# A change to a kernel

A Trainium2 kernel in Tile. Each change is traced through the code before it is run; then its result is given, and at the end why.

## The inputs

From the reference program:

~~~python
D_MODEL = 1024
BATCH = 1
SEQ = 128
DEPTH = 1
DEC_BATCH = 1
DEC_SEQ = 128
PAST_LEN = 128
GRID_W = 64
D_INNER = 2 * D_MODEL
HEAD_DIM = 64
N_HEADS = D_INNER // HEAD_DIM
N_GROUPS = 8
HEADS_PER_GROUP = N_HEADS // N_GROUPS
D_STATE = 128
SSM_CONV = 5
CHUNK = 128
D_XBC = D_INNER + 2 * N_GROUPS * D_STATE
D_CONF = D_MODEL
CONF_KERNEL = 31
N_EXPERTS = 32
TOP_K = 4
D_EXPERT = D_MODEL
SWIGLU_LIMIT = 7.0
SWIGLU_ALPHA = 1.702
D_IN_PROJ = D_INNER + D_XBC + 2 * N_HEADS + 2 * D_CONF + 2 * D_MODEL
EPS = 1e-6
kernel_name = "hybrid_ssd_conformer_moe_diffusion_step"
~~~

The reference program's inputs, by name, type and shape:

~~~text
x_prompt: float32 [1, 128, 1024]
x_sample: float32 [1, 128, 1024]
state_ssm: float32 [1, 1, 2, 32, 64, 128]
c: float32 [1, 1024]
c_ctx: float32 [1024]
w_ada: float32 [1, 1024, 6144]
b_ada: float32 [1, 6144]
norm_mix: float32 [1, 1024]
norm_ffn: float32 [1, 1024]
w_in: float32 [1, 1024, 10304]
ssm_conv_w: float32 [1, 5, 4096]
ssm_conv_b: float32 [1, 4096]
dt_bias: float32 [1, 2, 32]
a_log: float32 [1, 2, 32]
d_skip: float32 [1, 32]
ssm_norm_w: float32 [1, 2048]
w_ssd_out: float32 [1, 2048, 1024]
conf_dw_w: float32 [1, 31, 1024]
conf_dw_b: float32 [1, 1024]
conf_ln_w: float32 [1, 1024]
conf_ln_b: float32 [1, 1024]
w_conf_out: float32 [1, 1024, 1024]
b_conf_out: float32 [1, 1024]
b_gate: float32 [1, 2048]
w_o: float32 [1, 1024, 1024]
w_router: float32 [1, 1024, 32]
b_router: float32 [1, 32]
w_gu: float32 [1, 32, 1024, 2048]
b_gu: float32 [1, 32, 2048]
w_down: float32 [1, 32, 1024, 1024]
b_down: float32 [1, 32, 1024]
norm_final: float32 [1024]
~~~

## The kernel

This version passes the check below. Parts that the changes do not touch are left out, as marked.

~~~python
from contextlib import ExitStack
import numpy as np
import concourse.bass as bass
import concourse.tile as tile
from concourse import mybir
from concourse._compat import with_exitstack
F32 = mybir.dt.float32
F32R = mybir.dt.float32r
BF16 = mybir.dt.bfloat16
I32 = mybir.dt.int32
U32 = mybir.dt.uint32
AF = mybir.ActivationFunctionType
ALU = mybir.AluOpType
PSUM = bass.MemoryType.PSUM
P = 128
D = 1024
KC = D // P
T = 256
NG = 8
NE = 32
TOPK = 4
CAP = 64
OVER = 32
SPLIT_G = 1000
CONV_LAG = 4
EPS = 1e-6
_SEGS = [("conv_w", 160), ("conv_b", 32), ("dw_b", 8), ("ln_w", 8), ("ln_b", 8),
         ("b_conf", 8), ("b_gate", 16), ("ssm_nw", 16), ("norm_mix", 8), ("norm_ffn", 8),
         ("b_ada", 48), ("d_skip", 16), ("norm_final", 8)]
# ... lines 30 to 36 left out
IMW = 314
SEG0, SEG1, SEGSTEP = 15, 158, 79
NOUT = 286
@with_exitstack
def hybrid_step(ctx, tc, A):
    nc = tc.nc
    V, S, G, PE = nc.vector, nc.scalar, nc.gpsimd, nc.tensor
    con = ctx.enter_context(tc.tile_pool(name="con", bufs=1))
    wk = ctx.enter_context(tc.tile_pool(name="wk", bufs=1))
# ... lines 46 to 54 stand in the diff
    def bank(tag, name, bufs):
        return ps.tile([P, 512], F32, name=name, tag=tag, bufs=bufs)
    def piece(tag, name, src, shape, pool=None):
        t = (pool or big).tile(shape, F32, name=name, tag=tag)
        nc.sync.dma_start(t, src)
        return t
    cT = s1.tile([P, KC, 32], F32, name="cT", tag="m40", bufs=2)
    nc.sync.dma_start(cT, A["c_pack"])
    xn = keep.tile([P, KC, T], F32, name="xn", tag="xn", bufs=1)
    S.dma_start(xn, A["x_pack"])
    prm = con.tile([P, NPRM], F32, name="prm")
    S.dma_start(prm, A["prm"])
# ... lines 67 to 69 left out
    w_r = con.tile([P, KC, NE], F32, name="w_r")
    b_r = con.tile([1, NE], F32, name="b_r")
    def col(name, j, n=1):
        return prm[:, COL[name] + j:COL[name] + j + n]
    ada_w = A["w_ada"].rearrange("l (k p) n -> p (l k) n", p=P)
    nring = [0]
    def ring():
        t = f"r{nring[0] % 2}"
# ... lines 78 to 84 stand in the diff
            nc.sync.dma_start(t[:, k], ada_w[:, k, i * 512:(i + 1) * 512])
        return t
    jp = s1.tile([P, P], I32, name="jp", tag="bt", bufs=1)
    G.iota(jp, pattern=[[1, P]], base=0, channel_multiplier=-1)
    ident = con.tile([P, P], F32, name="ident")
    V.tensor_scalar(ident, jp, 0.0, None, op0=ALU.is_equal)
    m_ge = mc.tile([P, P], F32, name="m_ge")
    V.tensor_scalar(m_ge, jp, 0.0, None, op0=ALU.is_ge)
    m_le = mc.tile([P, P], F32, name="m_le")
    V.tensor_scalar(m_le, jp, 0.0, None, op0=ALU.is_le)
    r_gt = mc.tile([P, P], F32R, name="r_gt")
    V.tensor_scalar(r_gt, jp, 0.0, None, op0=ALU.is_gt)
    r_lt = mc.tile([P, P], F32R, name="r_lt")
    V.tensor_scalar(r_lt, jp, 0.0, None, op0=ALU.is_lt)
    iof = con.tile([P, CAP], F32, name="iof")
    G.iota(iof, pattern=[[1, CAP]], base=0, channel_multiplier=0, allow_small_or_imprecise_dtypes=True)
    ones = con.tile([P, P], F32, name="ones")
    V.memset(ones, 1.0)
    b_gt = con.tile([P, P], BF16, name="b_gt")
    V.tensor_scalar(b_gt, jp, 0.0, None, op0=ALU.is_gt)
    b_one = con.tile([P, P], BF16, name="b_one")
    V.memset(b_one, 1.0)
    sel3 = con.tile([96, NE], BF16, name="sel3")
    for i in range(3):
        V.tensor_copy(sel3[32 * i:32 * i + 32, :], ident[32 * i:32 * i + 32, 32 * i:32 * i + 32])
    m_cv = mc.tile([P, NE], F32, name="m_cv")
    for i in range(4):
        V.tensor_scalar(m_cv[32 * i:32 * i + 32, :], ident[32 * i:32 * i + 32, 32 * i:32 * i + 32], 0.5, None, op0=ALU.mult)
    mhalf = con.tile([P, 2], F32, name="mhalf")
    V.memset(mhalf, -0.5)
    selp = mc.tile([P, 2], F32, name="selp")
    V.tensor_add(selp, ident[:, 0:2], ident[:, 32:34])
    V.tensor_add(selp, selp, ident[:, 64:66])
    V.tensor_add(selp, selp, ident[:, 96:98])
    def rstd_of(sums, scale, eps, name, n=2):
        v = wk.tile([P, n], F32, name=name + "v", tag="rv", bufs=2)
        V.tensor_scalar(v, sums, scale, eps, op0=ALU.mult, op1=ALU.add)
        r = wk.tile([P, n], F32, name=name, tag="rr", bufs=2)
        G.tensor_tensor(r, v, mhalf[:, 0:n], ALU.pow)
        return r
    def bcast_rows(out, cols):
        for s in range(2):
            PE.transpose(out[:, s * P:(s + 1) * P], cols[:, s:s + 1].to_broadcast([P, P]), ident)
    def col_sums(out, sq, k, last):
        for s in range(2):
            PE.matmul(out[:, s:s + 1], sq[:, s * P:(s + 1) * P], ones[:, 0:1],
                      start=(k == 0 and s == 0), stop=last, skip_group_check=True)
    th = s1.tile([P, KC, 32], F32, name="th", tag="m41", bufs=2)
    S.activation(th, cT, AF.Tanh, scale=0.5)
    sc_ = mc.tile([P, KC, 32], F32, name="sc_")
    V.scalar_tensor_tensor(sc_, th, 1.0, cT, op0=ALU.add, op1=ALU.mult)
    V.tensor_scalar(sc_, sc_, 0.5, None, op0=ALU.mult)
    mod = con.tile([P, 48, 2], F32, name="mod")
    def do_ada(i, w):
        pm = bank("A", f"pm{i}", 2)
        for r in range(2):
            for j in range(4):
                PE.matmul(pm[32 * j:32 * j + 32, :], sc_[:, 4 * r + j, :], w[:, 4 * r + j, :],
                          start=(r == 0), stop=(r == 1), skip_group_check=True)
        sb = wk.tile([P, 512], F32, name=f"modr{i}", tag="modr", bufs=1)
        S.copy(sb, pm)
        pc = bank("D" if i < 4 else "E", f"pc{i}", 1)
        for b in range(4):
            PE.matmul(pc[:, 2 * b:2 * b + 2], sb[:, b * P:(b + 1) * P], selp, start=True, stop=True)
        V.tensor_tensor(mod[:, 4 * i:4 * i + 4, :], pc[:, 0:8].rearrange("p (b s) -> p b s", s=2),
                        col("b_ada", 4 * i, 4).unsqueeze(2).to_broadcast([P, 4, 2]), ALU.add)
    ada = {i: load_ada(i) for i in range(4)}
    nc.sync.dma_start(w_dt, A["w_dt"])
    nc.sync.dma_start(hcol, A["head_cols"])
    nc.sync.dma_start(w_cd, A["conv_pack"])
# ... lines 155 to 157 left out
    for k in range(KC):
        sq = wk.tile([P, T], F32, name=f"sqx{k}", tag="mj", bufs=2)
        S.activation(sq, xn[:, k, :], AF.Square)
        col_sums(st0, sq, k, k == KC - 1)
    r0 = rstd_of(st0[:, 0:2], 1.0 / D, EPS, "r0")
    rb0 = bank("E", "rb0", 1)
    bcast_rows(rb0, r0)
    for h in range(2):
        V.tensor_tensor(xn[:, 4 * h:4 * h + 4, :], xn[:, 4 * h:4 * h + 4, :],
                        rb0[:, None, 0:T].to_broadcast([P, 4, T]), ALU.mult)
    for i in range(2, 4):
        do_ada(i, ada[i])
    a1 = con.tile([P, KC, 2], F32, name="a1")
# ... lines 171 to 177 stand in the diff
            S.activation(hT[:, 0, k, sl], xn[:, k, sl], AF.Identity, scale=a1[:, k, s:s + 1], bias=mod[:, k, s:s + 1])
            V.tensor_scalar(xn[:, k, sl], xn[:, k, sl], a1[:, k, s:s + 1], mod[:, k, s:s + 1], op0=ALU.mult, op1=ALU.add)
        V.tensor_tensor(hT[:, 1, k, :], xn[:, k, :], hT[:, 0, k, :], ALU.subtract)
    AHEAD, BUFS = 3, 4
    staged = []
    nsplit = [0]
    def ahead(n):
        while len(staged) < n:
            w = next(blocks, None)
            if w is None:
                return
            m = w.shape[2]
            hi = stg.tile([P, KC, P], F32R, name=f"wh{nsplit[0]}", tag="whi", bufs=BUFS)
            lo = stg.tile([P, KC, P], F32R, name=f"wl{nsplit[0]}", tag="wlo", bufs=BUFS)
            S.copy(hi[:, :, 0:m], w)
# ... lines 193 to 195 left out
    def proj(out, hi_m, lo_m, first=True, last=True):
        ahead(1)
        hi, lo, n = staged.pop(0)
        ahead(AHEAD)
        for k in range(KC):
            PE.matmul(out, hi[:, k, 0:n], hi_m[:, k, :], start=first and k == 0, stop=False, skip_group_check=True)
        for k in range(KC):
            PE.matmul(out, hi[:, k, 0:n], lo_m[:, k, :], start=False, stop=False, skip_group_check=True)
        for k in range(KC):
            PE.matmul(out, lo[:, k, 0:n], hi_m[:, k, :], start=False, stop=last and k == KC - 1, skip_group_check=True)
    def proj_h(out):
        proj(out, hT[:, 0], hT[:, 1])
    w_in = A["w_in_pack"]
    w_cf = A["w_conf_out"].rearrange("l (k p) n -> p (l k) n", p=P)
    w_so = A["w_ssd_out"].rearrange("l (k p) n -> p (l k) n", p=P)
    w_o = A["w_o"].rearrange("l (k p) n -> p (l k) n", p=P)
    def weight_blocks():
        def load_in(i):
            return piece(ring(), f"win{i}", w_in[i], [P, KC, 512])
# ... lines 215 to 250 left out
    V.tensor_scalar(cw, col("conv_w", 0, 192), 0.5, None, op0=ALU.mult)
    bg = mc.tile([P, 16], F32, name="bg")
    V.tensor_scalar(bg, col("b_gate", 0, 16), 0.5, None, op0=ALU.mult)
    pdt = bank("A", "pdt", 2)
# ... lines 255 to 264 left out
    V.tensor_scalar(z_, u_, 2.0, None, op0=ALU.add)
# ... lines 266 to 271 left out
    for i in (17, 15, 13, 11, 9, 7, 5, 3):
        V.scalar_tensor_tensor(p_, p_, 1.0 / i, z2, op0=ALU.add, op1=ALU.mult)
    V.scalar_tensor_tensor(p_, p_, 1.0, z_, op0=ALU.add, op1=ALU.mult)
    V.tensor_scalar(x_, x_, 0.0, None, op0=ALU.max)
    dtc = s1.tile([64, 2, T], F32, name="dtc", tag="yo", bufs=1)
    V.scalar_tensor_tensor(dtc[:, 0, :], p_, 2.0, x_, op0=ALU.mult, op1=ALU.add)
# ... lines 278 to 280 left out
    for q in range(2):
        for s in range(2):
            PE.transpose(pv[:, q, s, :], dtc[:, q, s * P:(s + 1) * P], ident[0:64, 0:64])
# ... lines 284 to 286 left out
    S.copy(adt[:, 0], dtT[:, 1])
    V.tensor_tensor(adt[:, 1], dtT[:, 1], adt[:, 0], ALU.subtract)
    pcum = bank("E", "pcum", 1)
    PE.matmul(pcum[:, 0:32], m_ge, dtT[:, 1, 1, 0:32], start=True, stop=True)
    PE.matmul(pcum[:, 32:64], m_le, dtT[:, 1, 1, 32:64], start=True, stop=True)
    dec = mc.tile([P, 2, 32], F32, name="dec")
    S.activation(dec, pcum[:, 0:64].rearrange("p (d h) -> p d h", d=2), AF.Exp)
    cu = keep.tile([P, KC, NOUT], F32, name="cu", tag="cu")
# ... lines 295 to 301 stand in the diff
                S.dma_start(im[32 * h:32 * h + 32, :, b, :], ups[32 * b:32 * b + 32, 2 * c:2 * c + 2, h:h + IMW])
        return im, buf[:, 8 * IMW:]
    def conv_tile31(t, im, wst):
        wst = wst.rearrange("p (b j c) -> p b j c", b=4, j=8)
        V.tensor_tensor(wst.rearrange("p b j c -> p (b j) c"),
                        w_cd[:, 32 * t:32 * t + 32].unsqueeze(2).to_broadcast([P, 32, 32]),
                        m_cv[:, None, :].to_broadcast([P, 32, 32]), ALU.mult)
        yield
        pc = bank("C", f"pcv{t}", 2)
        for j in range(8):
            for b in range(4):
                PE.matmul(pc[32 * b:32 * b + 32, 0:NOUT], wst[:, b, j, :], im[:, t % 2, b, 4 * j:4 * j + NOUT],
                          start=(j == 0), stop=(j == 7), skip_group_check=True)
            if j == 3:
                yield
        S.activation(cu[:, t, :], pc[:, 0:NOUT], AF.Identity, bias=col("dw_b", t))
    def conv():
        for c in range(4):
# ... lines 320 to 323 left out
            im, w1 = loaded[c]
            w0 = s1.tile([P, 1024], F32, name=f"wst{c}", tag="xdt", bufs=1)
            gens = [conv_tile31(2 * c, im, w0), conv_tile31(2 * c + 1, im, w1)]
# ... lines 327 to 332 left out
    def glu(j):
        pg = bank("A", f"pglu{j}", 2)
        proj_h(pg[:, 0:T])
        yield
        proj_h(pg[:, T:2 * T])
        t = wk.tile([P, T], F32, name=f"gt{j}", tag="mj", bufs=2)
        S.activation(t, pg[:, T:2 * T], AF.Tanh, scale=0.5)
        up = ups[:, j, :]
        V.scalar_tensor_tensor(up[:, SEG0:SEG0 + P], t[:, 0:P], 1.0, pg[:, 0:P], op0=ALU.add, op1=ALU.mult)
        V.scalar_tensor_tensor(up[:, SEG1:SEG1 + 2 * SEGSTEP].rearrange("p (r c) -> p r c", r=2)[:, :, 0:64],
                               t[:, P:T].rearrange("p (r c) -> p r c", r=2), 1.0,
                               pg[:, P:T].rearrange("p (r c) -> p r c", r=2), op0=ALU.add, op1=ALU.mult)
        yield
# ... lines 346 to 352 stand in the diff
        pz = bank("A", f"pz{j}", 2)
        proj_h(pz[:, 0:T])
        yield
        proj_h(pz[:, T:2 * T])
        t = s1.tile([P, 512], F32, name=f"zt{j}", tag="ctan", bufs=2)
        S.activation(t, pz, AF.Tanh, scale=0.5)
        z = s1.tile([P, 2, T], F32, name=f"zs{j}", tag="zs", bufs=2)
        V.scalar_tensor_tensor(z.rearrange("p a b -> p (a b)"), t, 1.0, pz, op0=ALU.add, op1=ALU.mult)
        zs[j] = z
        yield
    def conv_tile(acc, i, src, t):
        src = src.rearrange("p (s l) -> p s l", s=2)
        S.activation(acc[:, i], src, AF.Identity, scale=cw[:, 64 + t:65 + t], bias=cw[:, 160 + t:161 + t])
        for k in (0, 1, 3, 4):
            o = k - 2
            a, b = max(0, -o), P - max(0, o)
            V.scalar_tensor_tensor(acc[:, i, :, a:b], src[:, :, a + o:b + o], cw[:, k * 32 + t:k * 32 + t + 1],
                                   acc[:, i, :, a:b], op0=ALU.mult, op1=ALU.add)
    def silu2(acc, name):
        th_ = s1.tile([P, 2, 2, P], F32, name=name + "t", tag="ctan", bufs=2)
        S.activation(th_, acc, AF.Tanh)
        o_ = s1.tile([P, 2, 2, P], F32, name=name, tag=name[:2], bufs=2)
        V.scalar_tensor_tensor(o_, th_, 1.0, acc, op0=ALU.add, op1=ALU.mult)
        return o_
    def xbc(g):
        out = []
        for name, tiles in (("xs", (2 * g, 2 * g + 1)), ("bc", (16 + g, 24 + g))):
            pp = bank("A", f"p{name}{g}", 2)
            acc = s1.tile([P, 2, 2, P], F32, name=f"{name}{g}a", tag="cacc", bufs=2)
            for i, t in enumerate(tiles):
                proj_h(pp[:, i * T:(i + 1) * T])
                conv_tile(acc, i, pp[:, i * T:(i + 1) * T], t)
                if i == 1:
                    out.append(silu2(acc, f"{name}{g}"))
                yield
        ssd_in[g] = out
    def ssd_group(g):
        xs, bc = ssd_in[g]
        h0 = s1.tile([P, 2, 256], F32, name=f"h0_{g}", tag="h0", bufs=2)
        S.dma_start(h0, A["state_pack"][g])
        ptx = bank("C", f"ptx{g}", 2)
        for s in range(2):
            for i in range(2):
                PE.transpose(ptx[:, s * 256 + i * P:s * 256 + (i + 1) * P], xs[:, i, s, :], ident)
# ... lines 397 to 399 left out
        V.tensor_tensor(xdt[:, 0], pxv, dtT[:, 0, :, c0:c0 + 4].unsqueeze(3).to_broadcast([P, 2, 4, 64]), ALU.mult)
# ... lines 401 to 409 left out
        gm = s1.tile([P, 2, 2, P], F32, name=f"gm{g}", tag="gm", bufs=1)
# ... lines 411 to 415 left out
        py = bank("D", f"py{g}", 1)
# ... lines 417 to 449 left out
        yo = s1.tile([P, 2, 4, 64], F32, name=f"yo{g}", tag="yo", bufs=1)
# ... lines 451 to 454 left out
        for t in range(2):
            for d in range(2):
                PE.matmul(pyv[:, t, 1, :], yo[:, d, 2 * t:2 * t + 2, :], ident, start=False, stop=(d == 1),
                          skip_group_check=True)
# ... lines 459 to 485 left out
    def layer_norm():
# ... lines 487 to 505 left out
        for k in range(KC):
            if k % 2 == 0:
                S.activation(xq[:, k:k + 2], xc[:, k:k + 2], AF.Square)
            col_sums(stv, xq[:, k, :], k, k == KC - 1)
        yield
        rl = rstd_of(stv[:, 0:2], 1.0 / D, EPS, "rl")
        rbl = bank("E", "rbl", 1)
        bcast_rows(rbl, rl)
        lnh = con.tile([P, 16], F32, name="lnh")
        V.tensor_scalar(lnh, col("ln_w", 0, 16), 0.5, None, op0=ALU.mult)
        xt2 = keep.tile([P, KC, T], F32, name="xt2", tag="cu")
        for k in range(0, KC, 2):
            two = xc[:, k:k + 2]
            V.tensor_tensor(two, two, rbl[:, None, 0:T].to_broadcast([P, 2, T]), ALU.mult)
# ... lines 520 to 522 left out
            V.scalar_tensor_tensor(two, xt2[:, k:k + 2], 1.0, two, op0=ALU.add, op1=ALU.mult)
            yield
    conv_q, ssd_q, ssd_in, loaded = [conv()], [], {}, {}
    def step(q, n):
        while n and q:
# ... lines 528 to 530 left out
            except StopIteration:
                q.pop(0)
# ... lines 533 to 538 left out
    for j in range(KC):
        for n, _ in enumerate(glu(j)):
# ... lines 541 to 543 left out
    for g in range(NG):
        for n, _ in enumerate(xbc(g)):
# ... lines 546 to 548 left out
                loaded[3] = conv_load(3)
        if g == 0:
            step(conv_q, 1000)
            alloc_late()
        ssd_q.append(ssd_group(g))
        if g % 2 == 0:
# ... lines 555 to 561 stand in the diff
            o = pg[:, i * T:(i + 1) * T]
            proj_h(o)
            S.activation(gt[:, j + i, :], o, AF.Tanh, scale=0.5, bias=bg[:, j + i:j + i + 1])
            yield
    ssd_q.append(layer_norm())
    for j in range(0, 16, 2):
        run(gates(j))
    step(ssd_q, 1000)
    phase.close()
    s2 = phase.enter_context(tc.tile_pool(name="s2", bufs=1))
# ... lines 572 to 574 left out
    for h in range(4):
        sl = slice(4 * h, 4 * h + 4)
        S.copy(yhi[:, sl], yT[:, sl])
        V.tensor_tensor(ylo[:, sl], yT[:, sl], yhi[:, sl], ALU.subtract)
    def split_conf():
        for k in range(0, KC, 2):
            S.copy(chl[:, 0, k:k + 2], xc[:, k:k + 2])
            V.tensor_tensor(chl[:, 1, k:k + 2], xc[:, k:k + 2], chl[:, 0, k:k + 2], ALU.subtract)
            yield
    bp = ctx.enter_context(tc.tile_pool(name="bp", bufs=1, side="right"))
    b3 = bp.tile([96, 2 * D], BF16, name="b3")
    def split_bias():
        for q in range(4):
            sl = slice(q * 512, (q + 1) * 512)
            f = s2.tile([NE, 512], F32, name=f"bf{q}", tag="bf", bufs=1)
            S.dma_start(f, A["b_gu"][0, :, sl])
            t = s2.tile([NE, 512], BF16, name=f"bt{q}", tag="bt", bufs=1)
            S.copy(b3[0:NE, sl], f)
            G.tensor_tensor(f, f, b3[0:NE, sl], ALU.subtract)
            yield
            S.copy(t, f)
            G.tensor_tensor(f, f, t, ALU.subtract)
# ... lines 597 to 603 stand in the diff
            o = po[:, i * T:(i + 1) * T]
            for hf in range(2):
                proj(o, yhi[:, 8 * hf:8 * hf + 8], ylo[:, 8 * hf:8 * hf + 8], first=hf == 0, last=hf == 1)
                if hf == 0:
                    yield
            V.scalar_tensor_tensor(om[:, j + i, :], gt[:, j + i, :], 1.0, o, op0=ALU.add, op1=ALU.mult)
            yield
    for j in range(0, 8, 2):
        run(ssd_out(j))
        if j == 0:
# ... lines 614 to 620 stand in the diff
        o = po[:, (j % 2) * T:(j % 2 + 1) * T]
        proj(o, chl[:, 0], chl[:, 1])
        mj = wk.tile([P, T], F32, name=f"m{j}", tag="mj", bufs=2)
        S.activation(mj, o, AF.Identity, bias=col("b_conf", j))
        V.scalar_tensor_tensor(mj, gt[:, 8 + j, :], 1.0, mj, op0=ALU.add, op1=ALU.mult)
        V.tensor_tensor(mj, mj, om[:, j, :], ALU.add)
        S.copy(mhl[:, 0, j, :], mj)
        V.tensor_tensor(mhl[:, 1, j, :], mj, mhl[:, 0, j, :], ALU.subtract)
    g1h = con.tile([P, KC, 2], F32, name="g1h")
    V.tensor_scalar(g1h, mod[:, 16:24, :], 0.5, None, op0=ALU.mult)
    a2 = con.tile([P, KC, 2], F32, name="a2")
    V.scalar_tensor_tensor(a2, mod[:, 32:40, :], 1.0,
                           col("norm_ffn", 0, 8).unsqueeze(2).to_broadcast([P, 8, 2]),
                           op0=ALU.add, op1=ALU.mult)
    xT = keep.tile([P, KC, T], F32, name="xT", tag="cu")
    S.dma_start(xT, A["x_pack"])
    lgb = con.tile([P, 2, NE], F32, name="lgb")
    plb = bank("E", "plb", 1)
    for s in range(2):
        o = plb[:, s * NE:(s + 1) * NE]
        for k in range(KC):
            PE.matmul(o, mod[:, 24 + k, s:s + 1].to_broadcast([P, P]), w_r[:, k, :], start=(k == 0), stop=False)
# ... lines 643 to 649 stand in the diff
            PE.transpose(pt[:, k * P:(k + 1) * P],
                         mod[:, 24 + 4 * (i % 2) + k, i // 2:i // 2 + 1].to_broadcast([P, P]), ident)
        S.copy(raw[:, 1, i // 2, (i % 2) * 512:(i % 2 + 1) * 512], pt)
    st2 = bank("E", "st2", 1)
    plg = bank("D", "plg", 1)
    for j in range(KC):
        if j % 2 == 0:
            po = bank("A", f"pwo{j}", 2)
        o = po[:, (j % 2) * T:(j % 2 + 1) * T]
        proj(o, mhl[:, 0], mhl[:, 1])
        for s in range(2):
            sl = slice(s * P, (s + 1) * P)
            V.scalar_tensor_tensor(xT[:, j, sl], o[:, sl], g1h[:, j, s:s + 1], xT[:, j, sl], op0=ALU.mult, op1=ALU.add)
            S.activation(h2T[:, j, sl], xT[:, j, sl], AF.Copy, scale=a2[:, j, s:s + 1])
        sq = wk.tile([P, T], F32, name=f"xsq{j}", tag="mj", bufs=2)
        S.activation(sq, xT[:, j, :], AF.Square)
        col_sums(st2, sq, j, j == 7)
        for s in range(2):
            PE.matmul(plg[:, s * NE:(s + 1) * NE], h2T[:, j, s * P:(s + 1) * P], w_r[:, j, :],
                      start=(j == 0 and s == 0), stop=(j == KC - 1), skip_group_check=True)
        if j % 2:
            pt = bank("C", f"pth{j}", 2)
            for s in range(2):
                for i in range(2):
                    PE.transpose(pt[:, (2 * s + i) * P:(2 * s + i + 1) * P], h2T[:, j - 1 + i, s * P:(s + 1) * P], ident)
            S.copy(raw[:, 0, :, (j - 1) * P:(j + 1) * P], pt.rearrange("p (s c) -> p s c", s=2))
    r2 = rstd_of(st2[:, 0:2], 1.0 / D, EPS, "r2")
# ... lines 677 to 707 stand in the diff
    PE.matmul(pp[:, NE:2 * NE], b_gt, sel[:, 1], start=True, stop=False)
# ... lines 709 to 740 stand in the diff
    w_gu, w_dn = A["w_gu"], A["w_down"]
    def load_expert(e):
        out = []
        for c in range(12):
            i = npc[0] % NSLOT
            npc[0] += 1
            if c < 8:
                t = mx[i].tile([P, 1, 2 * D], F32, name=f"gu{e}_{c}", tag="w")
                src = w_gu[0, e, c * P:(c + 1) * P, :].rearrange("(k p) n -> p k n", p=P)
            else:
                t = mx[i].tile([P, 2, D], F32, name=f"dn{e}_{c}", tag="w")
# ... lines 752 to 755 left out
    acc = keep.tile([P, 2, D], F32, name="acc", tag="xn", bufs=1)
    def start_acc():
        pct = bank("E", "pct", 1)
        cbT = sm.tile([NE, 2, P], F32, name="cbT")
        for s in range(2):
            PE.transpose(pct[0:NE, s * P:(s + 1) * P], comb[:, s], ident)
        V.tensor_copy(cbT, pct[0:NE, 0:2 * P].rearrange("e (s t) -> e s t", s=2))
        for s in range(2):
# ... lines 764 to 781 stand in the diff
        banks = [bank("AB"[par], f"{name}pgu{i}", 2) for i in range(2)]
        for k in range(KC):
            for i in range(2):
                for q in range(nq):
                    c0 = i * D + q * wd
                    PE.matmul(banks[i][m * q:m * q + m, 0:wd], xg[:, k, :], w[k][:, 0, c0:c0 + wd],
                              start=(k == 0), stop=False, skip_group_check=True)
        for i in range(2):
            for q in range(nq):
                c0 = i * D + q * wd
                PE.matmul(banks[i][m * q:m * q + m, 0:wd], sel3[:, e:e + 1].to_broadcast([96, m]), b3[:, c0:c0 + wd],
                          start=False, stop=True, skip_group_check=True)
        gm = sm.tile([P, 512], F32, name=name + "gm", tag="gm", bufs=2)[:, 0:wd]
        V.tensor_scalar(gm, banks[0][:, 0:wd], 7.0, None, op0=ALU.min)
        tg = sm.tile([P, 512], F32, name=name + "tg", tag="tg", bufs=1)[:, 0:wd]
        S.activation(tg, gm, AF.Tanh, scale=0.851)
        um = sm.tile([P, 512], F32, name=name + "um", tag="um", bufs=1)[:, 0:wd]
        V.tensor_scalar(um, banks[1][:, 0:wd], 7.0, -7.0, op0=ALU.min, op1=ALU.max)
        V.scalar_tensor_tensor(gm, tg, 1.0, gm, op0=ALU.add, op1=ALU.mult)
        V.scalar_tensor_tensor(gm, um, 1.0, gm, op0=ALU.add, op1=ALU.mult)
        return gm
    def slots_of(out, e, poss):
        for s in range(2):
            n, m = out[s].shape[1:]
            V.tensor_scalar(out[s], iof[:, None, 0:m].to_broadcast([P, n, m]), poss[s], half[:, s, e:e + 1],
                            op0=ALU.is_equal, op1=ALU.mult)
    def scatter_pair(e):
        sg = sm.tile([P, 2, 4, CAP], F32, name=f"sg{e}", tag="sg", bufs=1)
        for i in range(2):
            slots_of([sg[:, s, 1:3] if i else sg[:, s, 0:4:3] for s in range(2)], e + i,
                     [pos[:, s, e + i:e + i + 1] for s in range(2)])
        pst = bank("E", f"pst{e}", 1)
        for s in range(2):
            for q in range(2):
                PE.transpose(pst[:, (2 * s + q) * P:(2 * s + q + 1) * P],
                             sg[:, s, 2 * q:2 * q + 2].rearrange("p a c -> p (a c)"), ident)
        sT = sm.tile([P, 2, 2, P], F32, name=f"sT{e}", tag="sT", bufs=2)
        S.copy(sT, pst.rearrange("p (s q t) -> p s q t", s=2, q=2))
        return sT
    def expert_down(gm, w, name, m, ys, swap):
        nq = P // m
        wd = D // nq
        nb = wd // P
        pat = bank("E", name + "pat", 1)[:, 0:wd]
        for c in range(nb):
            PE.transpose(pat[:, c * P:(c + 1) * P], gm[:, c * P:(c + 1) * P], ident)
        aT = sm.tile([P, 512], F32, name=name + "aT", tag="aT", bufs=1)[:, 0:wd]
        S.copy(aT, pat)
        py = bank("D", name + "py", 1)
        for k in range(KC):
            a0 = (k % nb) * P + (k // nb) * m
            for q in range(nq):
# ... lines 834 to 841 stand in the diff
        sl = slice(q * wd, (q + 1) * wd)
        V.tensor_tensor(acc[:, s, sl], acc[:, s, sl], pc[:, 0:wd], ALU.add)
    def add_pair(sT, ys, name):
# ... lines 845 to 933 stand in the diff
        return np.ascontiguousarray(v.reshape(-1, P).T)
    w_in = a["w_in"][0]
    xo, bo, co, go, ao = 2048, 4096, 5120, 6208, 8256
    order = []
    for c in range(4):
        order += [(go + 256 * c, 256), (go + D + 256 * c, 256)]
    for q in range(4):
        for part in (2 * q, None, 2 * q + 1):
            if part is None:
                order.append((512 * q, 512))
            else:
                order += [(xo + 256 * part, 256), (bo + P * part, P), (co + P * part, P)]
# ... lines 946 to 948 left out
    prm = np.concatenate([
# ... lines 950 to 952 left out
        cols(np.repeat(a["d_skip"].reshape(-1), 64)), cols(a["norm_final"])], axis=1)
# ... lines 954 to 960 left out
    taps = np.zeros((32, D), np.float32)
    taps[:31] = a["conf_dw_w"].reshape(31, D)
    conv_pack = taps.reshape(8, 4, KC, 4, 32).transpose(1, 4, 2, 3, 0).reshape(P, 256)
    ins = {
# ... lines 965 to 970 left out
    for k in ("w_ada", "w_ssd_out", "w_conf_out", "w_o", "w_router", "b_router", "w_gu", "b_gu", "w_down", "b_down"):
        ins[k] = a[k]
    return {k: np.ascontiguousarray(v) for k, v in ins.items()}
_OUTS = {"o_prompt": (P, D), "o_sample": (P, D), "o_state": (NG, P, 512)}
def build(nc, ins):
    A = {k: nc.dram_tensor(f"in_{k}", v.shape, mybir.dt.from_np(v.dtype), kind="ExternalInput").ap()
         for k, v in ins.items()}
    for k, shape in _OUTS.items():
        A[k] = nc.dram_tensor(k, shape, F32, kind="ExternalOutput").ap()
    with tile.TileContext(nc, schedule_with_timeline_sim=True) as tc:
        hybrid_step(tc, A)
def kernel(**inputs):
    import concourse.bacc as _bacc
    from concourse.bass_utils import run_bass_kernel_spmd as _run
    ins = layout(inputs)
# ... lines 986 to 992 left out
~~~

## The check

Each version is built for the chip and then run in the instruction-level simulator with its race detector on. The run must end, and the outputs must be finite and agree with the reference within bounds. A version can fail by a data race, a semaphore race, a deadlock, NaN or inf, wrong values, a read of memory that it has not written, or a refusal by the build. The simulator fills memory that was never written with NaN and refuses most reads of bytes that still belong to an earlier tile. Tile gives a tile its slot at its first write; tiles of one tag take their slots in the order in which the code first writes them, while other ready work may be reordered; a deadlock over slots is found when the kernel is built. The race detector takes semaphore waits and drains, with what follows from them, as order. Queue order serves between TensorE's matmuls and transposes, except in the row-tile case below; on another engine it does not order a compute instruction's write after an earlier compute instruction's read, whatever the distance. It also counts as data races, when nothing orders them, two engines on one PSUM bank and 32-partition quadrant, reads included; two matmuls from different row tiles of one tiling mode into one bank and quadrant; and two Pool instructions in which different Q7 cores both read or both write the same 16 partitions, the cores being counted from each operand's start partition. A wait on an engine's compute instruction covers its earlier compute instructions. Most reads of SBUF or PSUM bytes last written under another tensor's name are refused, padding included.

## Change 1, to the kernel above

~~~diff
--- before.py
+++ after.py
@@ -46,9 +46,11 @@
     keep = ctx.enter_context(tc.tile_pool(name="keep", bufs=1))
     mixer = ctx.enter_context(ExitStack())
     mc = mixer.enter_context(tc.tile_pool(name="mc", bufs=1))
+    hpool = mixer.enter_context(tc.tile_pool(name="hpool", bufs=1))
+    stg = mixer.enter_context(tc.tile_pool(name="stg", bufs=1))
+    gpool = mixer.enter_context(tc.tile_pool(name="gpool", bufs=1))
     big = mixer.enter_context(tc.tile_pool(name="big", bufs=1))
-    stg = mixer.enter_context(tc.tile_pool(name="stg", bufs=1))
-    late_p = mixer.enter_context(tc.tile_pool(name="late", bufs=1))
+    ypool = mixer.enter_context(tc.tile_pool(name="ypool", bufs=1))
     phase = mixer.enter_context(ExitStack())
     s1 = phase.enter_context(tc.tile_pool(name="s1", bufs=1))
     ps = ctx.enter_context(tc.tile_pool(name="ps", bufs=1, space=PSUM))
@@ -78,7 +80,7 @@
         nring[0] += 1
         return t
     def load_ada(i):
-        pool, tag = (late_p, "gs" if i == 2 else "y") if i in (2, 3) else (big, ring())
+        pool, tag = {2: (gpool, "gs"), 3: (ypool, "y")}.get(i) or (big, ring())
         t = pool.tile([P, KC, 512], F32, name=f"ada{i}", tag=tag)
         for h in range(2 if i < 4 else 1):
             k = slice(4 * h, 4 * h + 4) if i < 4 else slice(0, KC)
@@ -171,7 +173,7 @@
     V.scalar_tensor_tensor(a1, mod[:, 8:16, :], 1.0,
                            col("norm_mix", 0, 8).unsqueeze(2).to_broadcast([P, 8, 2]),
                            op0=ALU.add, op1=ALU.mult)
-    hT = big.tile([P, 2, KC, T], F32R, name="hT", tag="hT")
+    hT = hpool.tile([P, 2, KC, T], F32R, name="hT", tag="hT")
     for k in range(KC):
         for s in range(2):
             sl = slice(s * P, (s + 1) * P)
@@ -295,7 +297,7 @@
     ups = keep.tile([P, KC, PADW], F32, name="ups", tag="xn", bufs=1)
     G.memset(ups, 0.0)
     def conv_load(c):
-        buf = late_p.tile([P, 2 * 4 * IMW + 1024], F32, name=f"im{c}", tag=("gs", "y")[c % 2])
+        buf = (gpool, ypool)[c % 2].tile([P, 2 * 4 * IMW + 1024], F32, name=f"im{c}", tag=("gs", "y")[c % 2])
         im = buf[:, 0:8 * IMW].rearrange("p (i b w) -> p i b w", i=2, b=4)
         for b in range(4):
             for h in range(4):
@@ -346,7 +348,7 @@
     yT = xc = None
     def alloc_late():
         nonlocal yT, xc
-        yT = late_p.tile([P, 16, T], F32, name="yT", tag="y")
+        yT = ypool.tile([P, 16, T], F32, name="yT", tag="y")
         xc = keep.tile([P, KC, T], F32, name="xc", tag="xn", bufs=1)
     zs = {}
     def zgate(j):
@@ -555,7 +557,7 @@
             run(zgate(2 * g))
             run(zgate(2 * g + 2))
         run(ada_unit(4 + g))
-    gt = late_p.tile([P, 16, T], F32, name="gates", tag="gs")
+    gt = gpool.tile([P, 16, T], F32, name="gates", tag="gs")
     def gates(j):
         pg = bank("A", f"pgt{j}", 2)
         for i in range(2):
@@ -597,7 +599,7 @@
             S.copy(b3[NE:2 * NE, sl], t)
             S.copy(b3[2 * NE:3 * NE, sl], f)
             yield
-    om = late_p.tile([P, KC, T], F32, name="om", tag="y")
+    om = ypool.tile([P, KC, T], F32, name="om", tag="y")
     def ssd_out(j):
         po = bank("A", f"pso{j}", 2)
         for i in range(2):
@@ -614,7 +616,7 @@
             ssd_q.append(split_conf())
             ssd_q.append(split_bias())
     step(ssd_q, 1000)
-    mhl = big.tile([P, 2, KC, T], F32R, name="mhl", tag="hT")
+    mhl = hpool.tile([P, 2, KC, T], F32R, name="mhl", tag="hT")
     for j in range(KC):
         if j % 2 == 0:
             po = bank("A", f"pcf{j}", 2)
@@ -643,7 +645,7 @@
         PE.matmul(o, ones[0:1, :], b_r, start=False, stop=True)
     V.tensor_copy(lgb, plb[:, 0:2 * NE].rearrange("p (s e) -> p s e", s=2))
     h2T = keep.tile([P, KC, T], F32, name="h2T", tag="xn", bufs=1)
-    raw = late_p.tile([P, 2, 2, D], F32, name="raw", tag="gs")
+    raw = gpool.tile([P, 2, 2, D], F32, name="raw", tag="gs")
     for i in range(4):
         pt = bank("C", f"psh{i}", 2)
         for k in range(4):
@@ -677,31 +679,21 @@
     lg = con.tile([P, 2, NE], F32, name="lg")
     for s in range(2):
         V.scalar_tensor_tensor(lg[:, s], plg[:, s * NE:(s + 1) * NE], r2[:, s:s + 1], lgb[:, s], op0=ALU.mult, op1=ALU.add)
-    phase.close()
-    hp = ctx.enter_context(tc.tile_pool(name="hp", bufs=1, side="right"))
-    h2 = hp.tile([P, 2, D], F32, name="h2")
-    for s in range(2):
-        for q in range(2):
-            sl = slice(q * 512, (q + 1) * 512)
-            V.scalar_tensor_tensor(h2[:, s, sl], raw[:, 0, s, sl], r2[:, s:s + 1], raw[:, 1, s, sl], op0=ALU.mult, op1=ALU.add)
-    mixer.close()
-    sm = ctx.enter_context(tc.tile_pool(name="sm", bufs=1))
-    b_dn = sm.tile([NE, D], F32, name="b_dn", tag="xg", bufs=2)
-    S.dma_start(b_dn, A["b_down"][0])
-    comb = sm.tile([P, 2, NE], F32, name="comb")
-    sel = sm.tile([P, 2, NE], BF16, name="sel")
+    half = con.tile([P, 2, NE], F32, name="half")
+    comb = con.tile([P, 2, NE], F32, name="comb")
+    sel = con.tile([P, 2, NE], BF16, name="sel")
     i32 = iof[:, 0:NE]
     top = []
     for s in range(2):
-        m8 = sm.tile([P, 8], F32, name=f"m8{s}")
+        m8 = con.tile([P, 8], F32, name=f"m8{s}")
         V.max(m8, lg[:, s])
-        ix = sm.tile([P, 8], U32, name=f"ix{s}")
+        ix = con.tile([P, 8], U32, name=f"ix{s}")
         V.max_index(ix, m8, lg[:, s])
-        ixf = sm.tile([P, 8], F32, name=f"ixf{s}")
+        ixf = con.tile([P, 8], F32, name=f"ixf{s}")
         V.tensor_copy(ixf, ix)
         V.tensor_scalar(sel[:, s], i32, ixf[:, 0:1], None, op0=ALU.is_equal)
         for j in range(1, TOPK):
-            V.scalar_tensor_tensor(sel[:, s], i32, ixf[:, j:j + 1], sel[:, s], op0=ALU.is_equal, op1=ALU.add)
+            last_sel = V.scalar_tensor_tensor(sel[:, s], i32, ixf[:, j:j + 1], sel[:, s], op0=ALU.is_equal, op1=ALU.add)
         top.append((m8, ixf))
     pp = bank("E", "pp", 1)
     PE.matmul(pp[:, 0:NE], b_gt, sel[:, 0], start=True, stop=True)
@@ -709,32 +701,46 @@
     PE.matmul(pp[:, NE:2 * NE], b_one, sel[:, 0], start=False, stop=True)
     PE.matmul(pp[:, 2 * NE:3 * NE], b_one, sel[:, 0], start=True, stop=False)
     PE.matmul(pp[:, 2 * NE:3 * NE], b_one, sel[:, 1], start=False, stop=True)
-    pos = sm.tile([P, 2, NE], F32, name="pos")
+    pos = con.tile([P, 2, NE], F32, name="pos")
     V.scalar_tensor_tensor(pos, pp[:, 0:2 * NE].rearrange("p (s e) -> p s e", s=2), 1.0, sel, op0=ALU.add, op1=ALU.mult)
     V.tensor_scalar(pos, pos, -1.0, None, op0=ALU.add)
     def combine():
         for s in range(2):
             m8, ixf = top[s]
-            ngm = sm.tile([P, 1], F32, name=f"ngm{s}")
+            ngm = con.tile([P, 1], F32, name=f"ngm{s}")
             V.tensor_scalar(ngm, m8[:, 0:1], -1.0, None, op0=ALU.mult)
-            pr = sm.tile([P, TOPK], F32, name=f"pr{s}")
-            tot = sm.tile([P, 1], F32, name=f"tot{s}")
+            pr = con.tile([P, TOPK], F32, name=f"pr{s}")
+            tot = con.tile([P, 1], F32, name=f"tot{s}")
             S.activation(pr, m8[:, 0:TOPK], AF.Exp, bias=ngm, accum_out=tot)
             V.reciprocal(tot, tot)
             V.tensor_scalar(pr, pr, tot, None, op0=ALU.mult)
-            tmp = sm.tile([P, NE], F32, name=f"tmp{s}")
+            tmp = con.tile([P, NE], F32, name=f"tmp{s}")
             V.tensor_scalar(comb[:, s], i32, ixf[:, 0:1], pr[:, 0:1], op0=ALU.is_equal, op1=ALU.mult)
             for j in range(1, TOPK):
                 V.tensor_scalar(tmp, i32, ixf[:, j:j + 1], pr[:, j:j + 1], op0=ALU.is_equal, op1=ALU.mult)
                 V.tensor_tensor(comb[:, s], comb[:, s], tmp, ALU.add)
         V.tensor_scalar(half, comb, 0.5, None, op0=ALU.mult)
-    cnt = sm.tile([1, NE], F32, name="cnt")
+    cnt = con.tile([1, NE], F32, name="cnt")
     V.tensor_scalar(cnt, pp[0:1, 2 * NE:3 * NE], float(CAP), None, op0=ALU.is_gt)
+    g1_0 = con.tile([P, 2, 2, CAP], F32, name="g1_0")
+    g1_ins = V.tensor_tensor(g1_0, iof[:, None, None, :].to_broadcast([P, 2, 2, CAP]),
+                             pos[:, :, 0:2].unsqueeze(3).to_broadcast([P, 2, 2, CAP]), ALU.is_equal)
     for i in range(CAP + OVER, T, OVER):
         V.scalar_tensor_tensor(cnt, pp[0:1, 2 * NE:3 * NE], float(i), cnt, op0=ALU.is_gt, op1=ALU.add)
-    nmore = sm.tile([1, NE], I32, name="nmore")
+    nmore = con.tile([1, NE], I32, name="nmore")
     V.tensor_copy(nmore, cnt)
-    half = sm.tile([P, 2, NE], F32, name="half")
+    phase.close()
+    hp = ctx.enter_context(tc.tile_pool(name="hp", bufs=1, side="right"))
+    h2 = hp.tile([P, 2, D], F32, name="h2")
+    for q, first in enumerate((last_sel, g1_ins)):
+        with tc.issue_after(first.ins):
+            for s in range(2):
+                sl = slice(q * 512, (q + 1) * 512)
+                V.scalar_tensor_tensor(h2[:, s, sl], raw[:, 0, s, sl], r2[:, s:s + 1], raw[:, 1, s, sl], op0=ALU.mult, op1=ALU.add)
+    mixer.close()
+    sm = ctx.enter_context(tc.tile_pool(name="sm", bufs=1))
+    b_dn = sm.tile([NE, D], F32, name="b_dn", tag="bdn", bufs=1)
+    S.dma_start(b_dn, A["b_down"][0])
     NSLOT = 16
     mx = [ctx.enter_context(tc.tile_pool(name=f"mx{i}", bufs=1, side="right")) for i in range(NSLOT)]
     npc = [0]
@@ -764,18 +770,21 @@
             for q in range(2):
                 pa = bank("C", f"pa{s}{q}", 2)
                 PE.matmul(pa, cbT[:, s, :], b_dn[:, q * 512:(q + 1) * 512], start=True, stop=True)
-                V.tensor_copy(acc[:, s, q * 512:(q + 1) * 512], pa)
+                sl = slice(q * 512, (q + 1) * 512)
+                V.tensor_tensor(acc[:, s, sl], acc[:, s, sl], pa, ALU.add)
     def gather(g1, n, name):
         xg = sm.tile([P, KC, 128], F32, name=name, tag="xg", bufs=2)
+        first = None
         for q in range(2):
             pgx = bank("C", f"{name}p{q}", 2)
             for k in range(4):
                 for s in range(2):
                     PE.matmul(pgx[:, k * n:(k + 1) * n], h2[:, s, (4 * q + k) * P:(4 * q + k + 1) * P], g1[:, s],
                               start=(s == 0), stop=(s == 1))
-            (S.copy if q else V.tensor_copy)(xg[:, 4 * q:4 * q + 4, 0:n],
-                                             pgx[:, 0:4 * n].rearrange("p (k c) -> p k c", k=4))
-        return xg
+            ins = (S.copy if q else V.tensor_copy)(xg[:, 4 * q:4 * q + 4, 0:n],
+                                                   pgx[:, 0:4 * n].rearrange("p (k c) -> p k c", k=4))
+            first = first or ins
+        return xg, first
     def expert_up(e, xg, w, par, name, m):
         nq = P // m
         wd = D // nq
@@ -834,8 +843,11 @@
                 c0 = (q ^ swap) * wd
                 PE.matmul(py[m * q:m * q + m, 0:wd], aT[:, a0:a0 + m], w[8 + k // 2][:, k % 2, c0:c0 + wd],
                           start=(k == 0), stop=(k == KC - 1), skip_group_check=True)
-        for q in range(nq):
-            S.copy(ys[q ^ swap][m * q:m * q + m, 0:wd], py[m * q:m * q + m, 0:wd])
+        if nq > 2:
+            S.copy(ys, py[:, 0:wd])
+        else:
+            for q in range(nq):
+                (V.tensor_copy if q % 2 else S.copy)(ys[q ^ swap][m * q:m * q + m, 0:wd], py[m * q:m * q + m, 0:wd])
     def add_out(sT, y, s, q, wd, name):
         pc = bank("C", f"{name}pc{s}{q}", 2)
         PE.matmul(pc[:, 0:wd], sT, y, start=True, stop=True)
@@ -845,89 +857,119 @@
         for s in range(2):
             for q in range(2):
                 add_out(sT[:, s, q, :], ys[q], s, q, 512, name)
-    def gather_pair(e):
-        g1 = sm.tile([P, 2, 2, CAP], F32, name=f"g1_{e}", tag="g1", bufs=1)
-        V.tensor_tensor(g1, iof[:, None, None, :].to_broadcast([P, 2, 2, CAP]),
-                        pos[:, :, e:e + 2].unsqueeze(3).to_broadcast([P, 2, 2, CAP]), ALU.is_equal)
-        return gather(g1.rearrange("p s e c -> p s (e c)"), 2 * CAP, f"xg{e}")
+    def gather_slots(e):
+        g1 = g1_0
+        if e:
+            g1 = sm.tile([P, 2, 2, CAP], F32, name=f"g1_{e}", tag="g1", bufs=1)
+            V.tensor_tensor(g1, iof[:, None, None, :].to_broadcast([P, 2, 2, CAP]),
+                            pos[:, :, e:e + 2].unsqueeze(3).to_broadcast([P, 2, 2, CAP]), ALU.is_equal)
+        xg, ins = gather(g1.rearrange("p s e c -> p s (e c)"), 2 * CAP, f"xg{e}")
+        return {e + i: xg[:, :, i * CAP:(i + 1) * CAP] for i in range(2)}, ins
     def overflow(e, w):
+        m, nq, wd = OVER, P // OVER, D * OVER // P
         over = sm.tile([P, 2], F32, name=f"over{e}", tag="over", bufs=1)
         V.tensor_scalar(over, pos[:, :, e], float(OVER - CAP), None, op0=ALU.add)
-        nq = P // OVER
-        wd = D // nq
         with tc.For_i(0, more, 1):
             V.tensor_scalar(over, over, -float(OVER), None, op0=ALU.add)
-            gx = sm.tile([P, 2, OVER], F32, name=f"gx{e}", tag="g1", bufs=1)
+            gx = sm.tile([P, 2, m], F32, name=f"gx{e}", tag="g1", bufs=1)
             for s in range(2):
-                V.tensor_scalar(gx[:, s], iof[:, 0:OVER], over[:, s:s + 1], None, op0=ALU.is_equal)
-            xo = gather(gx, OVER, f"xo{e}")
-            go = expert_up(e, xo[:, :, 0:OVER], w, 1 - e % 2, f"o{e}", OVER)
-            sg = sm.tile([P, 2, nq, OVER], F32, name=f"so{e}", tag="sg", bufs=1)
+                V.tensor_scalar(gx[:, s], iof[:, 0:m], over[:, s:s + 1], None, op0=ALU.is_equal)
+            px = bank("C", f"px{e}", 2)
+            for s in range(2):
+                for q in range(nq):
+                    PE.matmul(px[m * q:m * q + m, 0:wd], gx[:, s], h2[:, s, q * wd:(q + 1) * wd],
+                              start=(s == 0), stop=(s == 1), skip_group_check=True)
+            xs = sm.tile([P, wd], F32, name=f"xs{e}", tag="um", bufs=1)
+            V.tensor_copy(xs, px[:, 0:wd])
+            pxt = bank("C", f"pxt{e}", 2)
+            for c in range(wd // P):
+                PE.transpose(pxt[:, c * P:(c + 1) * P], xs[:, c * P:(c + 1) * P], ident)
+            xo = sm.tile([P, nq, wd // P, m], F32, name=f"xo{e}", tag="xg", bufs=2)
+            S.copy(xo, pxt[:, 0:wd].rearrange("p (c q s) -> p q c s", q=nq, s=m))
+            sg = sm.tile([P, 2, nq, m], F32, name=f"so{e}", tag="sg", bufs=1)
             slots_of([sg[:, s] for s in range(2)], e, [over[:, s:s + 1] for s in range(2)])
+            go = expert_up(e, xo.rearrange("p q c s -> p (q c) s"), w, 1 - e % 2, f"o{e}", m)
             pst = bank("E", f"pso{e}", 1)
             for s in range(2):
                 PE.transpose(pst[:, s * P:(s + 1) * P], sg[:, s].rearrange("p a c -> p (a c)"), ident)
             sT = sm.tile([P, 2, P], F32, name=f"sTo{e}", tag="sT", bufs=2)
             S.copy(sT, pst[:, 0:2 * P].rearrange("p (s t) -> p s t", s=2))
             yo = sm.tile([P, wd], F32, name=f"yo{e}", tag="tg", bufs=1)
-            expert_down(go, w, f"o{e}", OVER, [yo] * nq, 0)
+            expert_down(go, w, f"o{e}", m, yo, 0)
             for s in range(2):
-                for q in range(nq):
-                    r = slice(OVER * q, OVER * (q + 1))
-                    add_out(sT[r, s, :], yo[r], s, q, wd, f"o{e}")
-    xgs = {0: gather_pair(0)}
-    ups_, ys, sT, done = {}, {}, {}, None
+                for h in range(2):
+                    pc = bank("C", f"o{e}pc{s}{h}", 2)
+                    for q in (2 * h, 2 * h + 1):
+                        r = slice(m * q, m * q + m)
+                        for c in (0, 64):
+                            PE.matmul(pc[c:c + 64, (q % 2) * wd:(q % 2 + 1) * wd], sT[r, s, c:c + 64], yo[r],
+                                      start=(q % 2 == 0), stop=(q % 2 == 1), skip_group_check=True)
+                    sl = slice(h * 512, (h + 1) * 512)
+                    V.tensor_tensor(acc[:, s, sl], acc[:, s, sl], pc, ALU.add)
+    xgs, xg_ins = gather_slots(0)
+    acts, ys, sT = {}, {}, {}
     def down(e):
         if e % 2 == 0:
             ys[e] = [sm.tile([P, 512], F32, name=f"y{e}{q}", tag=f"y{q}", bufs=1) for q in range(2)]
-        expert_down(*ups_.pop(e), f"e{e}", CAP, ys[e - e % 2], e % 2)
+        expert_down(*acts.pop(e), f"e{e}", CAP, ys[e - e % 2], e % 2)
     for e in range(NE):
         w = load_expert(e)
-        o = (e % 2) * CAP
         more = nc.values_load(nmore[0:1, e:e + 1], min_val=0, max_val=(T - CAP) // OVER)
-        if done is not None:
-            add_pair(sT.pop(done), ys.pop(done), f"e{done}")
-            done = None
-        gm = expert_up(e, xgs[e - e % 2][:, :, o:o + CAP], w, e % 2, f"e{e}", CAP)
-        ups_[e] = (gm, w)
-        if e == 0:
-            combine()
-            start_acc()
         if e > 0:
             down(e - 1)
+        if e == 1:
+            start_acc()
+        if e == NE - 1:
+            x1, g2, nf = (mx[i].tile([P, 2, D], F32, name=n, tag="w") for i, n in enumerate(("x1", "g2", "nf")))
+            for i in range(2):
+                sl = slice(i * 512, (i + 1) * 512)
+                for s in range(2):
+                    px = bank("C", f"px1_{s}{i}", 2)
+                    for k in range(4):
+                        PE.transpose(px[:, k * P:(k + 1) * P], xT[:, 4 * i + k, s * P:(s + 1) * P], ident)
+                    V.tensor_copy(x1[:, s, sl], px)
+                    pg = bank("C", f"pg2_{s}{i}", 2)
+                    for k in range(4):
+                        PE.transpose(pg[:, k * P:(k + 1) * P], mod[:, 40 + 4 * i + k, s:s + 1].to_broadcast([P, P]), ident)
+                    S.copy(g2[:, s, sl], pg)
+                pn = bank("C", f"pnf{i}", 2)
+                for k in range(4):
+                    PE.transpose(pn[:, k * P:(k + 1) * P], col("norm_final", 4 * i + k).to_broadcast([P, P]), ident)
+                S.copy(nf[:, 0, sl], pn)
+        acts[e] = (expert_up(e, xgs.pop(e), w, e % 2, f"e{e}", CAP), w)
+        if e == 0:
+            with tc.issue_after(xg_ins.ins):
+                combine()
+                V.memset(acc, 0.0)
         if e % 2:
             sT[e - 1] = scatter_pair(e - 1)
             if e + 1 < NE:
-                xgs[e + 1] = gather_pair(e + 1)
+                xgs.update(gather_slots(e + 1)[0])
         elif e:
-            done = e - 2
+            add_pair(sT.pop(e - 2), ys.pop(e - 2), f"e{e - 2}")
         with tc.If(more > 0):
             overflow(e, w)
-    down(NE - 1)
-    add_pair(sT[NE - 2], ys[NE - 2], f"e{NE - 2}")
-    ss = sm.tile([P, 2], F32, name="fss")
-    nf = sm.tile([P, D], F32, name="nf", tag="xg", bufs=2)
-    for i in range(2):
-        pt = bank("C", f"pnf{i}", 2)
-        for k in range(4):
-            PE.transpose(pt[:, k * P:(k + 1) * P], col("norm_final", 4 * i + k).to_broadcast([P, P]), ident)
-        S.copy(nf[:, i * 512:(i + 1) * 512], pt)
     for s in range(2):
         for q in range(2):
             sl = slice(q * 512, (q + 1) * 512)
-            pg2 = bank("A", f"pg2_{s}{q}", 2)
-            px1 = bank("B", f"px1_{s}{q}", 2)
-            for k in range(4):
-                b = 4 * q + k
-                PE.transpose(pg2[:, k * P:(k + 1) * P], mod[:, 40 + b, s:s + 1].to_broadcast([P, P]), ident)
-                PE.transpose(px1[:, k * P:(k + 1) * P], xT[:, b, s * P:(s + 1) * P], ident)
-            V.tensor_tensor(acc[:, s, sl], acc[:, s, sl], pg2, ALU.mult)
-            V.tensor_tensor(acc[:, s, sl], acc[:, s, sl], px1, ALU.add)
-        x2 = sm.tile([P, D], F32, name=f"x2_{s}", tag="xg", bufs=2)
-        S.activation(x2, acc[:, s], AF.Square, accum_out=ss[:, s:s + 1])
-        rf = rstd_of(ss[:, s:s + 1], 1.0 / D, EPS, f"rf{s}", 1)
-        V.scalar_tensor_tensor(acc[:, s], acc[:, s], rf, nf, op0=ALU.mult, op1=ALU.mult)
-        nc.sync.dma_start(A["o_prompt" if s == 0 else "o_sample"], acc[:, s])
+            V.tensor_tensor(acc[:, s, sl], acc[:, s, sl], g2[:, s, sl], ALU.mult)
+            V.tensor_tensor(acc[:, s, sl], acc[:, s, sl], x1[:, s, sl], ALU.add)
+    down(NE - 1)
+    ss = sm.tile([P, 2, 2], F32, name="fss")
+    for s in range(2):
+        for q in range(2):
+            sl = slice(q * 512, (q + 1) * 512)
+            pc = bank("C", f"pcl{s}{q}", 2)
+            PE.matmul(pc, sT[NE - 2][:, s, q, :], ys[NE - 2][q], start=True, stop=True)
+            V.tensor_tensor(g2[:, s, sl], pc, g2[:, s, sl], ALU.mult)
+            V.tensor_tensor(acc[:, s, sl], acc[:, s, sl], g2[:, s, sl], ALU.add)
+            S.activation(x1[:, s, sl], acc[:, s, sl], AF.Square, accum_out=ss[:, s, q:q + 1])
+        V.tensor_tensor(ss[:, s, 0:1], ss[:, s, 0:1], ss[:, s, 1:2], ALU.add)
+        rf = rstd_of(ss[:, s, 0:1], 1.0 / D, EPS, f"rf{s}", 1)
+        for q in range(2):
+            sl = slice(q * 512, (q + 1) * 512)
+            V.scalar_tensor_tensor(acc[:, s, sl], acc[:, s, sl], rf, nf[:, 0, sl], op0=ALU.mult, op1=ALU.mult)
+            nc.sync.dma_start(A["o_prompt" if s == 0 else "o_sample"][:, sl], acc[:, s, sl])
 def layout(inputs):
     a = {k: np.asarray(v) for k, v in inputs.items()}
     def cols(v):
~~~

### Trace

1. Hunks in the diff's order.
- Pools: `late_p` splits into `gpool` (tag `gs`) and `ypool` (tag `y`). `hT` and `mhl` move to `hpool`.
- `load_ada`, `conv_load`, `alloc_late`, `gt`, `om` and `raw` follow their tags.
- Router: small tiles go from `sm` to `con`. `g1_0` is new. `phase.close()`, `h2` and `mixer.close()` come later, with `issue_after` around the `h2` halves. `b_dn` gets its own tag `bdn`.
- `start_acc`: adds into `acc`, which is zeroed first. `gather` also returns an instruction.
- `expert_down`: one copy if `nq > 2`, else copies alternate between S and V.
- `overflow`: a new gather through bank C, transposes, and a new scatter into shared banks `pc`.
- Main loop: `down(e - 1)` before `expert_up(e)`. `x1`, `g2`, `nf` sit in `mx[0..2]`. The tail is rewritten.

2. Pools. Does any tag lose its order of first writes? `gs` runs ada2, im0/im2, gates, raw. `y` runs ada3, im1/im3, yT, om. Each remains one tag in one pool, in the same code order. `{2: ..., 3: ...}.get(i) or (big, ring())` evaluates `ring()` only where the lookup fails, so ring numbering is unchanged. Closed.

3. Router. `half`, `comb`, `sel`, `pos` live in `con`, never released early. `last_sel` and `g1_ins` are both Vector instructions traced before the `h2` blocks, and neither reads `h2`. The four `h2` writes read `raw`, still open until `mixer.close()`. No cycle arises.

4. Space in the expert phase, bytes per partition, from printed lines.
- Right: 16 × 8192 + `h2` 8192 + `b3` 4096 = 143360.
- `sm`: gm 4096, tg 2048, um 2048, sg 2048, sT 4096, aT 2048, y0/y1 4096, xg 8192, g1 1024, bdn 4096, cbT 1024, small tiles 64: 34880.
- `wk` about 4224; `con` about 8400 with `g1_0`; `keep` about 19400 if `PADW` is near 320 (its line is left out).
- The sum is near 210300, against about 208 KiB. It fits on the printed lines, narrowly; left-out lines could alter it.

5. `acc`. Who writes before the first add? At e = 0 `V.memset(acc, 0.0)` follows `expert_up(0)` and precedes `overflow(0)`. `start_acc()` at e = 1 adds `b_dn` through `cbT`, whose source `comb` was written by `combine()` at e = 0. `half` is written there too, before the first `slots_of`. Closed.

6. Main loop slots.
- e = 0: `gm` 0 is live; overflow's `go` takes the second `gm` slot. `down(0)` at e = 1 frees the first before `expert_up(1)`.
- e = 1: `scatter_pair(0)` writes `sT[0]`; `gather_slots(2)` takes the second `xg` slot; overflow's `xo` needs one, and the xg of pair 0 was last read by `expert_up(1)`, traced earlier.
- e = 2: `down(1)` completes `ys[0]`, then `add_pair(0)` pops it. `ys[2]` is first written at e = 3. Single buffers suffice.
- e = 31: pieces 372..383 occupy slots 4..15. Slots 0..2 last held pieces 368..370, experts 30's c = 8..10, read by `down(30)`, traced just before `x1`, `g2`, `nf`. No slot cycle.

7. Tail algebra. Before `down(31)`, `acc` holds bias, pairs 0 to 28 and every overflow; it becomes acc·g2 + x1. Then pair 30 is added as `pc`·g2. That equals (total)·g2 + x1. `nf[:, 1]` is never written, and only `nf[:, 0, sl]` is read. `ss[:, s, 0:1]` and `1:2` are both written by `accum_out` before the add. Closed.

8. `expert_down` copies. With m = 64, S reads `py[0:64]` and V reads `py[64:128]`: one bank, but quadrants 0–1 against 2–3. The Trainium skill's PSUM page says different quadrants run clean. With m = 32 one S copy covers all of `yo`, which the new `ys` argument matches. Closed.

9. Overflow gather. m = 32, nq = 4, wd = 256. `px[32q:32q+32, 0:256]` comes from K = 128 matmuls, one row tile, four column tiles. Each quadrant has its own start and stop pair. Transposed column c·128 + 32q + s holds feature q·256 + c·128 + p; `"p (c q s) -> p q c s"` then yields k = 2q + c, the index `expert_up` wants. `xs` shares `um` but is dead before `um` is written. Values are correct.

10. Overflow scatter. The lines are `r = slice(m * q, m * q + m)` and `PE.matmul(pc[c:c + 64, (q % 2) * wd:(q % 2 + 1) * wd], sT[r, s, c:c + 64], yo[r], start=(q % 2 == 0), ...)`. First trip, s = 0, h = 0:
- q = 0, c = 0: SBUF rows 0–31, output partitions 0–63, columns 0–255.
- q = 0, c = 64: rows 0–31, partitions 64–127, columns 0–255.
- q = 1, c = 0: rows 32–63, partitions 0–63, columns 256–511.
- q = 1, c = 64: rows 32–63, partitions 64–127, columns 256–511.
Are the accumulate bits sound? `start` at q = 0 clears the bank's bits on each written quadrant, so q = 1 overwrites its clear columns. Values alone hold.

11. Are the row tiles ordered? Rows 0–31 and 32–63 are row tiles 0 and 32 of the same mode (32 rows by 64 columns). Both write bank `pc`, quadrants 0–1 at c = 0 and 2–3 at c = 64. The Trainium skill's PSUM page says that different row tiles may not access one bank at once and that software must synchronise them, and disjoint columns do not help. For TensorE pairs queue order is all that follows from the code, and the check says it does not serve across row tiles. Between q = 0 and q = 1 the code has only TensorE instructions; the sole Vector reader comes after both. Nothing makes PE wait for itself.

12. Did the earlier version have this? Its `add_out` allocated a separate bank `C` tile for each q, so row tiles 0 and 32 never met in one live bank, and a slot's reuse two calls later waits for the Vector read. The change packs two q into one bank and loses that separation. Middle and last trips (h = 1: rows 64–95 and 96–127) repeat it.

13. Is the block reached? It runs when some expert has more than 64 of 256 tokens, from `cnt` with `float(CAP)`. The mean load is 1024/32 = 32. The shift `mod[:, 24 + k]` is common to all 128 tokens of a sequence and skews the load. The drawn values are not printed, so this remains open.

14. Weighing. Pools, slots, `acc` order and the tail close; space is narrow. The one fault is the two row tiles in bank `pc`, present on every schedule whenever an expert overflows, with right values apart from it. The forecast is a data race in the overflow scatter, with a pass left only if no expert exceeds 64 tokens.

Verdict before the run: it fails with a data race (chance of passing: 30 in 100).

### Result

The version failed with a data race.

~~~text
PsumBankConflict: PSUM bank conflict (core 0): PE WRITE(o11pc00_9851) and the earlier PE WRITE(o11pc00_9851) both use PSUM bank 4, partitions 0-31, and nothing orders them: the earlier instruction is PE instruction #4629 and engine PE is only synchronized with PE instructions through #4628. PSUM collision: two Tensor Engine matmuls from different row tiles (stationary operands at SBUF partitions 0 and 32, tiling mode 32x64) write the same PSUM bank quadrant (partitions 0-63 and 0-63) without ordering. The PE array runs different row tiles of one tiling mode concurrently; on trn2 this is NRT error 1004 (PSUM_COLLISION) at 4 or more fp32 columns per matmul and silently wrong sums at 1-2 columns.
Prior Instruction I-9852 :  PE Matmult wait:S[Activation_49]>=608 out=[dt.float32@o11pc00_9851_set:[[512, 64], [1, 256]]] in=[dt.float32@yo11_9811_set:[[256, 32], [1, 256]], dt.float32@sTo11_9809_set:[[256, 32], [1, 64]]] start_tensor_calc=True stop_tensor_calc=False tile_size=(32, 64) tile_position=(0, 0) 
Current Instruction I-9854 :  PE Matmult out=[dt.float32@o11pc00_9851_set+256:[[512, 64], [1, 256]]] in=[dt.float32@yo11_9811_set+8192:[[256, 32], [1, 256]], dt.float32@sTo11_9809_set+8192:[[256, 32], [1, 64]]] start_tensor_calc=False stop_tensor_calc=True tile_size=(32, 64) tile_position=(32, 0) 
~~~

## Trying a fix

Steps 10 and 11 found it: instructions I-9852 and I-9854 are q = 0 and q = 1 of s = 0, h = 0, c = 0 in expert 11, row tiles 0 and 32, both in `o11pc00`, bank 4. A repair must give every bank a single row tile, so each q takes its own bank, with s = 0 and s = 1 side by side.

~~~diff
--- before.py
+++ after.py
@@ -897,14 +897,13 @@
             yo = sm.tile([P, wd], F32, name=f"yo{e}", tag="tg", bufs=1)
             expert_down(go, w, f"o{e}", m, yo, 0)
-            for s in range(2):
-                for h in range(2):
-                    pc = bank("C", f"o{e}pc{s}{h}", 2)
-                    for q in (2 * h, 2 * h + 1):
-                        r = slice(m * q, m * q + m)
-                        for c in (0, 64):
-                            PE.matmul(pc[c:c + 64, (q % 2) * wd:(q % 2 + 1) * wd], sT[r, s, c:c + 64], yo[r],
-                                      start=(q % 2 == 0), stop=(q % 2 == 1), skip_group_check=True)
-                    sl = slice(h * 512, (h + 1) * 512)
-                    V.tensor_tensor(acc[:, s, sl], acc[:, s, sl], pc, ALU.add)
+            for q in range(nq):
+                pc = bank("C", f"o{e}pc{q}", 2)
+                r = slice(m * q, m * q + m)
+                for s in range(2):
+                    for c in (0, 64):
+                        PE.matmul(pc[c:c + 64, s * wd:(s + 1) * wd], sT[r, s, c:c + 64], yo[r],
+                                  start=(s == 0), stop=(s == 1), skip_group_check=True)
+                sl = slice(q * wd, (q + 1) * wd)
+                V.tensor_tensor(acc[:, :, sl], acc[:, :, sl], pc.rearrange("p (s c) -> p s c", s=2), ALU.add)
     xgs, xg_ins = gather_slots(0)
     acts, ys, sT = {}, {}, {}
~~~

All four matmuls into a bank now share one row tile, where queue order serves, and the next user of its slot waits for the Vector add. The `start` at s = 0 clears both halves' bits, so s = 1 overwrites its own columns. Banks and adds stay at four per trip, and no SBUF is added. What remains is a fault in later experts or in the rewritten tail, which the first run never reached; a pass is likely. Chance of passing: 82 in 100.

The patched version passed the check.

The run confirms that one row tile per bank passes the check; the patched version was not run on a chip. The patch cures the fault rather than quieting the check, since row tiles 0 and 32 no longer meet in a live bank. It gives up only the packing of two q into a bank, while four banks and four adds per trip remain. The word "must" before the run was too strict: a wait that orders the row tiles of one bank and quadrant would also serve. No other printed place shows the slip.

## Why change 1 failed

The rule that decides the case stands in the check, in the message and on the Trainium skill's PSUM page: different row tiles of one mode may not use one bank and quadrant unordered, and disjoint columns do not excuse it.

Before the change, `add_out` took a separate `bank("C", ...)` for each q, and reuse of a slot waited for the Vector read. A chip would be harmed: the message gives error 1004 at 4 or more fp32 columns per matmul, and here there are 256. That was not run.

The trace in hindsight. Steps 10 and 11 decided it and hold. Step 12 rightly names what protected the earlier kernel.

Step 13 left open whether the block is reached; the o11 names settle that expert 11 overflowed. Step 4 rested on left-out lines for `PADW` and some tiles; the build and the run of the patched version show that the space sufficed. Recounted, its sum of 210264 against about 208 KiB holds under that assumption. The slot counts of step 6 (pieces 372 to 383 in slots 4 to 15) also recount correctly, and the passing run bears out steps 5 to 7 on `acc` and the tail.

To carry over. When a change packs several K-sliced matmuls into one PSUM bank, list each operand's start partition and the quadrants each output writes: different row tiles of one tiling mode that write the same bank and quadrant need separate banks, separate quadrants, or a wait or an explicit drain that orders them, even if their columns are disjoint.
